# Re-paced background computation of the later modulation vectors, spread over the input projections and the output projection

A Trainium2 kernel in Tile, reviewed for correctness before it was run.

## The reference

~~~python
import math
import numpy as np
import jax
import jax.numpy as jnp
from jax import lax
D_MODEL = 2048
BATCH = 1
SEQ = 256
DEPTH = 1
CTX_LEN = 256
GRID_W = 64
MIX = D_MODEL
N_GROUPS = 4
GROUP = MIX // N_GROUPS
CHUNK = 64
EPS = 1e-6
GLA_HEADS = 4
GLA_DV = GROUP // GLA_HEADS
GLA_DK = GLA_DV // 2
GLA_LR = 16
GLA_TAU = 16.0
GDN_HEADS = 4
GDN_DK = GROUP // GDN_HEADS
GDN_DV = GDN_DK
CONV_W = 3
RW_HEAD = 64
RW_HEADS = GROUP // RW_HEAD
RW_DECAY_LR = 32
RW_A_LR = 32
RW_GATE_LR = 96
RW_DECAY_SCALE = math.exp(-0.5)
RW_GN_EPS = 64e-5
FFN = -(-(8 * D_MODEL) // (3 * 256)) * 256
PROJ_WIDTHS = (
    GLA_HEADS * GLA_DK, GLA_HEADS * GLA_DK, GROUP, GROUP, GLA_LR,
    3 * GROUP, GROUP, 2 * GDN_HEADS, 2 * GDN_HEADS,
    GROUP, GROUP, GROUP,
    3 * GROUP, RW_DECAY_LR + RW_A_LR, RW_GATE_LR,
)
PROJ = sum(PROJ_WIDTHS)
kernel_name = 'hybrid_parallel_groups_flow_block'
def _rmsnorm(x, g):
    xf = x.astype(jnp.float32)
    y = xf * lax.rsqrt(jnp.mean(xf * xf, axis=-1, keepdims=True) + EPS)
    return (y * g.astype(jnp.float32)).astype(x.dtype)
def _rms_heads(o, g):
    return o * lax.rsqrt(jnp.mean(o * o, axis=-1, keepdims=True) + EPS) * g
def _group_norm(y, w, bias):
    mu = jnp.mean(y, axis=-1, keepdims=True)
    var = jnp.mean(jnp.square(y - mu), axis=-1, keepdims=True)
    yn = (y - mu) * lax.rsqrt(var + RW_GN_EPS)
    return yn.reshape(y.shape[:-2] + (-1,)) * w + bias
def _l2norm(x):
    return x * lax.rsqrt(jnp.sum(x * x, axis=-1, keepdims=True) + EPS)
def _heads(t, n_heads):
    return t.reshape(t.shape[:-1] + (n_heads, t.shape[-1] // n_heads))
def _flip(t):
    return jnp.flip(t, axis=1)
def _to_chunks(t):
    return t.reshape((t.shape[0], t.shape[1] // CHUNK, CHUNK) + t.shape[2:])
def _conv3_rows(x, w, row_len):
    b, t, ch = x.shape
    rows = t // row_len
    xp = jnp.pad(x.reshape(b, rows, row_len, ch), ((0, 0), (0, 0), (1, 1), (0, 0)))
    y = xp[:, :, :-2] * w[0] + xp[:, :, 1:-1] * w[1] + xp[:, :, 2:] * w[2]
    return y.reshape(b, t, ch)
def _token_shift(x, mu):
    prev = jnp.pad(x, ((0, 0), (1, 0), (0, 0)))[:, :-1]
    return x + (prev - x) * mu
def _gla_scan(q, k, v, log_f, s0):
    b, t, h, dv = v.shape
    q, k, v, log_f = (_to_chunks(a) for a in (q, k, v, log_f))
    cum = jnp.cumsum(log_f, axis=2)
    last = cum[:, :, -1:]
    q_dec = q * jnp.exp(cum)
    k_inv = k * jnp.exp(-cum)
    k_end = k * jnp.exp(last - cum)
    lower = jnp.tril(jnp.ones((CHUNK, CHUNK), bool))
    att = jnp.where(lower, jnp.einsum('bnihd,bnjhd->bnhij', q_dec, k_inv), 0.0)
    o_intra = jnp.einsum('bnhij,bnjhv->bnihv', att, v)
    d_state = jnp.einsum('bnjhd,bnjhv->nbhdv', k_end, v)
    chunk_decay = jnp.moveaxis(jnp.exp(last[:, :, 0]), 1, 0)
    def step(s, inp):
        dec, ds = inp
        return dec[..., None] * s + ds, s
    s_fin, s_start = lax.scan(step, s0, (chunk_decay, d_state))
    o_inter = jnp.einsum('bnihd,nbhdv->bnihv', q_dec, s_start)
    return (o_intra + o_inter).reshape(b, t, h, dv), s_fin
def _gdn_scan(q, k, v, log_a, beta, s0):
    b, t, h, dv = v.shape
    dk = q.shape[-1]
    hm = lambda a: jnp.moveaxis(_to_chunks(a), 3, 2)
    q, k, v, log_a, beta = (hm(a) for a in (q, k, v, log_a, beta))
    q = q * dk ** -0.5
    cum = jnp.cumsum(log_a, axis=-1)
    lower = jnp.tril(jnp.ones((CHUNK, CHUNK), bool))
    strict = jnp.tril(jnp.ones((CHUNK, CHUNK), bool), -1)
    decay = jnp.exp(jnp.where(lower, cum[..., :, None] - cum[..., None, :], -jnp.inf))
    kk = jnp.einsum('bnhid,bnhjd->bnhij', k, k)
    lmat = jnp.where(strict, beta[..., None] * kk * decay, 0.0) + jnp.eye(CHUNK, dtype=kk.dtype)
    rhs = jnp.concatenate([v * beta[..., None], k * (beta * jnp.exp(cum))[..., None]], axis=-1)
    sol = lax.linalg.triangular_solve(lmat, rhs, left_side=True, lower=True, unit_diagonal=True)
    u, w = sol[..., :dv], sol[..., dv:]
    a_qk = jnp.einsum('bnhid,bnhjd->bnhij', q, k) * decay
    k_end = k * jnp.exp(cum[..., -1:] - cum)[..., None]
    chunk_decay = jnp.exp(cum[..., -1])
    cm = lambda a: jnp.moveaxis(a, 1, 0)
    def step(s, inp):
        u_i, w_i, ke_i, dec_i = inp
        v_new = u_i - jnp.einsum('bhcd,bhdv->bhcv', w_i, s)
        s_next = dec_i[..., None, None] * s + jnp.einsum('bhcd,bhcv->bhdv', ke_i, v_new)
        return s_next, (s, v_new)
    s_fin, (s_start, v_new) = lax.scan(step, s0, (cm(u), cm(w), cm(k_end), cm(chunk_decay)))
    o = (jnp.einsum('bnhcd,nbhdv->bnhcv', q * jnp.exp(cum)[..., None], s_start)
         + jnp.einsum('bnhij,nbhjv->bnhiv', a_qk, v_new))
    return jnp.moveaxis(o, 2, 3).reshape(b, t, h, dv), s_fin
def _rwkv7_scan(r, w, k, v, kk, a, s0):
    tm = lambda t: jnp.moveaxis(t, 1, 0)
    def step(s, inp):
        r_t, w_t, k_t, v_t, kk_t, a_t = inp
        sa = jnp.einsum('bhvk,bhk->bhv', s, kk_t)
        s = (s * w_t[:, :, None, :] - sa[..., None] * (kk_t * a_t)[:, :, None, :]
             + v_t[..., None] * k_t[:, :, None, :])
        return s, jnp.einsum('bhvk,bhk->bhv', s, r_t)
    s_fin, y = lax.scan(step, s0, tuple(tm(t) for t in (r, w, k, v, kk, a)))
    return tm(y), s_fin
def _rwkv7_direction(p_rkv, p_wa, s0, mu_rkv, mu_wa, w0, w2, a0, a2, k_k, k_a, r_k):
    x_rkv = _token_shift(p_rkv, mu_rkv)
    x_wa = _token_shift(p_wa, mu_wa)
    r, k, v = jnp.split(x_rkv, 3, axis=-1)
    w_lo, a_lo = jnp.split(x_wa, [RW_DECAY_LR], axis=-1)
    decay = jnp.exp(-RW_DECAY_SCALE * jax.nn.sigmoid(w0 + jnp.tanh(w_lo) @ w2))
    a = jax.nn.sigmoid(a0 + a_lo @ a2)
    kk = _l2norm(_heads(k * k_k, RW_HEADS))
    k = k * (1.0 + (a - 1.0) * k_a)
    r, k, v, a, decay = (_heads(t, RW_HEADS) for t in (r, k, v, a, decay))
    y, s_fin = _rwkv7_scan(r, decay, k, v, kk, a, s0)
    bonus = jnp.sum(r * k * r_k, axis=-1, keepdims=True) * v
    return y, bonus, s_fin
def _mix(n, row_len, init, lp):
    b, t, _ = n.shape
    offs = tuple(int(o) for o in np.cumsum(PROJ_WIDTHS)[:-1])
    (g_q, g_k, g_v, g_r, g_lo, d_qkv, d_z, d_a, d_b, c_b, c_c, c_h, r_rkv, r_wa, r_g) = jnp.split(
        (n @ lp['w_in']).astype(jnp.float32), offs, axis=-1)
    q = _heads(g_q, GLA_HEADS) * GLA_DK ** -0.5
    k = _heads(g_k, GLA_HEADS)
    v = _heads(g_v, GLA_HEADS)
    log_f = [_heads(jax.nn.log_sigmoid(g_lo @ lp['gla_a_up'][i] + lp['gla_a_b'][i]) / GLA_TAU, GLA_HEADS)
             for i in range(2)]
    o_f, s_gla_f = _gla_scan(q, k, v, log_f[0], init[0])
    o_b, s_gla_b = _gla_scan(_flip(q), _flip(k), _flip(v), _flip(log_f[1]), init[1])
    y_gla = _rms_heads(o_f + _flip(o_b), lp['gla_norm_g']) * jax.nn.silu(_heads(g_r, GLA_HEADS))
    qkv = jax.nn.silu(_conv3_rows(d_qkv, lp['gdn_conv'], row_len))
    q, k, v = (_heads(a, GDN_HEADS) for a in jnp.split(qkv, 3, axis=-1))
    q, k = _l2norm(q), _l2norm(k)
    log_a = -jnp.exp(lp['gdn_a_log']) * jax.nn.softplus(d_a.reshape(b, t, 2, GDN_HEADS) + lp['gdn_dt_bias'])
    beta = jax.nn.sigmoid(d_b.reshape(b, t, 2, GDN_HEADS))
    o_f, s_gdn_f = _gdn_scan(q, k, v, log_a[:, :, 0], beta[:, :, 0], init[2])
    o_b, s_gdn_b = _gdn_scan(_flip(q), _flip(k), _flip(v), _flip(log_a[:, :, 1]), _flip(beta[:, :, 1]), init[3])
    y_gdn = _rms_heads(o_f + _flip(o_b), lp['gdn_norm_g']) * jax.nn.silu(_heads(d_z, GDN_HEADS))
    y_sc = c_b * _conv3_rows(c_c * c_h, lp['sc_conv'], row_len)
    def dir_args(i):
        return (lp['rw_mu_rkv'][i], lp['rw_mu_wa'][i], lp['rw_w0'][i], lp['rw_w2'][i],
                lp['rw_a0'][i], lp['rw_a2'][i], lp['rw_kk'], lp['rw_ka'], lp['rw_rk'])
    y_f, bo_f, s_rw_f = _rwkv7_direction(r_rkv, r_wa, init[4], *dir_args(0))
    y_b, bo_b, s_rw_b = _rwkv7_direction(_flip(r_rkv), _flip(r_wa), init[5], *dir_args(1))
    y_rw = (_group_norm(y_f + _flip(y_b), lp['rw_gn_w'], lp['rw_gn_b'])
            + (bo_f + _flip(bo_b)).reshape(b, t, GROUP))
    y_rw = y_rw * (jax.nn.sigmoid(r_g) @ lp['rw_g2'])
    y = jnp.concatenate([y_gla.reshape(b, t, GROUP), y_gdn.reshape(b, t, GROUP), y_sc, y_rw],
                        axis=-1).astype(n.dtype)
    return y @ lp['w_out'], (s_gla_f, s_gla_b, s_gdn_f, s_gdn_b, s_rw_f, s_rw_b)
def _modulation(cond, w, bias):
    m = jax.nn.silu(cond) @ w + bias
    return [a[:, None, :] for a in jnp.split(m, 6, axis=-1)]
def _modnorm(h, g, shift, scale):
    return _rmsnorm(h, g) * (1.0 + scale) + shift
def _swiglu(h, w_gu, w_down):
    gate, up = jnp.split(h @ w_gu, 2, axis=-1)
    return (jax.nn.silu(gate) * up) @ w_down
def _zero_states(b):
    z = lambda h, d1, d2: jnp.zeros((b, h, d1, d2), jnp.float32)
    return (z(GLA_HEADS, GLA_DK, GLA_DV), z(GLA_HEADS, GLA_DK, GLA_DV),
            z(GDN_HEADS, GDN_DK, GDN_DV), z(GDN_HEADS, GDN_DK, GDN_DV),
            z(RW_HEADS, RW_HEAD, RW_HEAD), z(RW_HEADS, RW_HEAD, RW_HEAD))
def setup_inputs(seed: int = 0) -> dict:
    key = jax.random.key(seed)
    keys = iter(jax.random.split(key, 48))
    def nrm(shape, std):
        return std * jax.random.normal(next(keys), shape, jnp.float32)
    def uni(shape, lo, hi):
        return jax.random.uniform(next(keys), shape, jnp.float32, lo, hi)
    L, D = DEPTH, D_MODEL
    dt = jnp.exp(uni((L, 2, GDN_HEADS), math.log(1e-3), math.log(1e-1)))
    return {
        'x': nrm((BATCH, SEQ, D), 1.0),
        'c': nrm((BATCH, D), 1.0),
        'ctx': nrm((BATCH, CTX_LEN, D), 1.0),
        'c_ctx': nrm((D,), 1.0),
        'ada_w': nrm((L, D, 6 * D), 0.5 * D ** -0.5),
        'ada_b': nrm((L, 6 * D), 0.02),
        'norm1_g': 1.0 + nrm((L, D), 0.02),
        'norm2_g': 1.0 + nrm((L, D), 0.02),
        'w_in': nrm((L, D, PROJ), D ** -0.5),
        'w_out': nrm((L, MIX, D), MIX ** -0.5),
        'gla_a_up': nrm((L, 2, GLA_LR, GLA_HEADS * GLA_DK), GLA_LR ** -0.5),
        'gla_a_b': nrm((L, 2, GLA_HEADS * GLA_DK), 0.5),
        'gla_norm_g': 1.0 + nrm((L, GLA_DV), 0.02),
        'gdn_conv': nrm((L, CONV_W, 3 * GROUP), 0.5),
        'gdn_a_log': jnp.log(uni((L, 2, GDN_HEADS), 1.0, 16.0)),
        'gdn_dt_bias': dt + jnp.log(-jnp.expm1(-dt)),
        'gdn_norm_g': 1.0 + nrm((L, GDN_DV), 0.02),
        'sc_conv': nrm((L, CONV_W, GROUP), 0.5),
        'rw_mu_rkv': uni((L, 2, 3 * GROUP), 0.0, 1.0),
        'rw_mu_wa': uni((L, 2, RW_DECAY_LR + RW_A_LR), 0.0, 1.0),
        'rw_w0': uni((L, 2, GROUP), -2.0, 2.0),
        'rw_w2': nrm((L, 2, RW_DECAY_LR, GROUP), RW_DECAY_LR ** -0.5),
        'rw_a0': nrm((L, 2, GROUP), 0.5),
        'rw_a2': nrm((L, 2, RW_A_LR, GROUP), RW_A_LR ** -0.5),
        'rw_g2': nrm((L, RW_GATE_LR, GROUP), RW_GATE_LR ** -0.5),
        'rw_kk': 0.85 + nrm((L, GROUP), 0.02),
        'rw_ka': 1.0 + nrm((L, GROUP), 0.02),
        'rw_rk': nrm((L, RW_HEADS, RW_HEAD), 0.1),
        'rw_gn_w': 1.0 + nrm((L, GROUP), 0.02),
        'rw_gn_b': nrm((L, GROUP), 0.02),
        'ffn_w_gu': nrm((L, D, 2 * FFN), D ** -0.5),
        'ffn_w_down': nrm((L, FFN, D), FFN ** -0.5),
        'final_g': 1.0 + nrm((D,), 0.02),
    }
def reference(x, c, ctx, c_ctx, ada_w, ada_b, norm1_g, norm2_g, w_in, w_out,
              gla_a_up, gla_a_b, gla_norm_g, gdn_conv, gdn_a_log, gdn_dt_bias, gdn_norm_g,
              sc_conv, rw_mu_rkv, rw_mu_wa, rw_w0, rw_w2, rw_a0, rw_a2, rw_g2, rw_kk, rw_ka,
              rw_rk, rw_gn_w, rw_gn_b, ffn_w_gu, ffn_w_down, final_g):
    h_x, h_c = x, ctx
    zero = _zero_states(x.shape[0])
    for l in range(DEPTH):
        lp = dict(w_in=w_in[l], w_out=w_out[l], gla_a_up=gla_a_up[l], gla_a_b=gla_a_b[l],
                  gla_norm_g=gla_norm_g[l], gdn_conv=gdn_conv[l], gdn_a_log=gdn_a_log[l],
                  gdn_dt_bias=gdn_dt_bias[l], gdn_norm_g=gdn_norm_g[l], sc_conv=sc_conv[l],
                  rw_mu_rkv=rw_mu_rkv[l], rw_mu_wa=rw_mu_wa[l], rw_w0=rw_w0[l], rw_w2=rw_w2[l],
                  rw_a0=rw_a0[l], rw_a2=rw_a2[l], rw_g2=rw_g2[l], rw_kk=rw_kk[l], rw_ka=rw_ka[l],
                  rw_rk=rw_rk[l], rw_gn_w=rw_gn_w[l], rw_gn_b=rw_gn_b[l])
        m_x = _modulation(c, ada_w[l], ada_b[l])
        m_c = _modulation(c_ctx[None, :], ada_w[l], ada_b[l])
        o_c, ctx_states = _mix(_modnorm(h_c, norm1_g[l], m_c[0], m_c[1]), h_c.shape[1], zero, lp)
        o_x, _ = _mix(_modnorm(h_x, norm1_g[l], m_x[0], m_x[1]), GRID_W, ctx_states, lp)
        h_x = h_x + m_x[2] * o_x
        h_x = h_x + m_x[5] * _swiglu(_modnorm(h_x, norm2_g[l], m_x[3], m_x[4]), ffn_w_gu[l], ffn_w_down[l])
        if l < DEPTH - 1:
            h_c = h_c + m_c[2] * o_c
            h_c = h_c + m_c[5] * _swiglu(_modnorm(h_c, norm2_g[l], m_c[3], m_c[4]), ffn_w_gu[l], ffn_w_down[l])
    return _rmsnorm(h_x, final_g)
_first_inputs = setup_inputs
def setup_inputs(seed=0):
    import zlib
    import numpy as np
    out = dict(_first_inputs(seed))
    spreads = {}
    factors = {}
    for name, (base, spread) in spreads.items():
        noise = np.random.default_rng([zlib.crc32(name.encode()), seed]).standard_normal(out[name].shape)
        drawn = base * np.exp(spread * noise) if base else spread * noise
        out[name] = jnp.asarray(drawn.astype(out[name].dtype))
    for name, factor in factors.items():
        out[name] = (out[name] * factor).astype(out[name].dtype)
    return out
_narrow_inputs = setup_inputs
def setup_inputs(seed=0):
    out = dict(_narrow_inputs(seed))
    wider = {'c_ctx': 3.8,
     'norm1_g': 7.64,
     'norm2_g': 10.91,
     'gla_a_up': 5.05,
     'gla_norm_g': 12.0,
     'gdn_a_log': 7.71,
     'gdn_norm_g': 12.0,
     'rw_mu_wa': 3.7,
     'rw_w2': 5.25,
     'rw_a0': 3.36,
     'rw_kk': 12.0,
     'rw_ka': 12.0,
     'rw_gn_w': 12.0,
     'rw_gn_b': 12.0,
     'final_g': 3.09}
    for name, times in wider.items():
        mean = out[name].mean()
        out[name] = (mean + times * (out[name] - mean)).astype(out[name].dtype)
    return out
_drawn_inputs = setup_inputs
def setup_inputs(seed=0):
    import zlib
    import numpy as np
    out = dict(_drawn_inputs(seed))
    spreads = {}
    factors = {'gla_a_b': 4.317, 'rw_w0': 3.187, 'rw_kk': 7.438, 'rw_gn_w': 2.84, 'rw_gn_b': 2.765}
    for name, (base, spread) in spreads.items():
        noise = np.random.default_rng([zlib.crc32(name.encode()), seed]).standard_normal(out[name].shape)
        drawn = base * np.exp(spread * noise) if base else spread * noise
        out[name] = jnp.asarray(drawn.astype(out[name].dtype))
    for name, factor in factors.items():
        out[name] = (out[name] * factor).astype(out[name].dtype)
    return out
~~~

## The kernel before

This version passed the check below.

Parts that the change does not touch are left out, as marked.

~~~python
import math
from contextlib import ExitStack
import numpy as np
import concourse.bass as bass
import concourse.tile as tile
from concourse import mybir
from concourse._compat import with_exitstack
F32 = mybir.dt.float32
F32R = mybir.dt.float32r
AF = mybir.ActivationFunctionType
ALU = mybir.AluOpType
PSUM = bass.MemoryType.PSUM
DRAM = bass.MemoryType.DRAM
P = 128
D = 2048
KT = D // P
T = 256
FFN = 5632
FT = FFN // P
EPS = 1e-6
GN_EPS = 64e-5
RW_S = math.exp(-0.5)
RW_M = 32.0 * RW_S
BIG = 1.0e30
NR, ND = 4, 1
OFF = dict(g_q=0, g_k=256, g_v=512, g_r=1024, g_lo=1536, d_q=1552, d_k=2064, d_v=2576, d_z=3088,
           d_a=3600, c_b=3616, c_c=4128, c_h=4640, r_r=5152, r_k=5664, r_v=6176, r_wa=6688, r_g=6720)
SMALLS = ((OFF["g_lo"], 32, 0), (OFF["d_a"], 32, 32), (OFF["r_wa"], 64, 64))
ORDER = ("rw0:-50 pd3 pd2:550 pd1 gd0:650 pg0 gd1 pg1:-150 XX0 rw1 gl0 gd3 rw3 gd2:500 gl1:400 "
         "rw2:-150 PD0 PR0:-200 XX1 GD0:-100 RW0:50 PR1 PD3 PD1:150 RW1 PR2:350 PR3:-750 "
         "GD1 RW2 PD2:-1100 GD2:200 RW3 YY0:-450 GD3 PG1 PG0:-350 SC0:-250 GL0:50 GL1:-150 "
         "SC2:-3400 SC3:150 SC1 FF0").split()
LEVS = (16, 32, 64)
TILES = ([("small", 0)] + [(n, i) for n, k in (
    ("r_k", 4), ("r_v", 4), ("r_r", 4), ("d_k", 4), ("d_v", 4), ("d_q", 4), ("d_z", 4), ("g_k", 2), ("g_q", 2),
    ("g_v", 4), ("g_r", 4), ("r_g", 1), ("c_c", 4), ("c_h", 4), ("c_b", 4)) for i in range(k)])
TIDX = {t: i for i, t in enumerate(TILES)}
RUNS = [(n, NR) for n in ("r_k", "r_v")] + [(n, ND) for n in ("d_k", "d_v")]
EARLY = [(n, i) for n, k in RUNS for i in range(k)]
NE = len(EARLY) + 1
def _const_array():
    parts, off, n = [], {}, 0
    def add(name, a):
        nonlocal n
        off[name] = n
        parts.append(np.ascontiguousarray(a, dtype=np.float32))
        n += a.shape[1]
    i = np.arange(P)[:, None]
    j = np.arange(P)[None, :]
    add("ident", (i == j))
    for b in LEVS:
        add(f"lev{b}", (i // (2 * b) == j // (2 * b)) & (i // b != j // b))
    add("onesbd", (i // 64 == j // 64))
    i64, j64 = np.arange(P)[:, None] % 64, np.arange(64)[None, :]
    add("istack", (i64 == j64))
    add("strict0", (i64 > j64))
    add("strict1", (i64 < j64))
    one = np.ones((P, 64))
    add("caus0", np.concatenate([one, (i64 <= j64)], 1))
    add("caus1", np.concatenate([one, (i64 >= j64)], 1))
    add("dl0", np.where(j < i, 0.0, -BIG))
    add("dl1", np.where(j > i, 0.0, -BIG))
    add("at0", np.where(i <= j, 0.0, -BIG))
    add("at1", np.where(i >= j, 0.0, -BIG))
    add("id16", np.arange(P)[:, None] % 16 == np.arange(16)[None, :])
    add("blk16", np.arange(P)[:, None] // 16 == np.arange(8)[None, :])
    add("ones16", i // 16 == j // 16)
    q = i % 16
    add("row8", np.where(q < 8, q, 15 - q) == np.arange(8)[None, :])
    add("half", np.concatenate([q < 8, q >= 8], 1))
    add("side", np.concatenate([i // 16 % 2 == 0, i // 16 % 2 == 1], 1))
    add("id16r", np.arange(P)[:, None] % 16 == 15 - np.arange(16)[None, :])
    r = np.arange(32)[None, :]
    add("esel", ((i - 32) == r // 4))
    add("csel", (i % 32) == 1 - np.arange(2)[None, :])
    return np.concatenate(parts, 1), off
CONSTS, COFF = _const_array()
NCONST = CONSTS.shape[1]
def _param_layout():
    off, n = {}, 0
    for name, k in (("c", 16), ("cc", 16), ("n1g", 16), ("n2g", 16), ("adab", 96),
                    ("mu", 24), ("mus", 2), ("w0", 8), ("a0", 8), ("kk", 4), ("ka", 4), ("rk", 4),
                    ("gnw", 4), ("gnb", 4), ("conv", 36), ("scconv", 12), ("ab", 4), ("glag", 1),
                    ("gdng", 1), ("dtb", 1), ("alog", 1)):
        off[name] = n
        n += k
    return off, n
POFF, NPAR = _param_layout()
def _pack_params(a):
    out = np.zeros((P, NPAR), np.float32)
    def put(name, v):
        v = np.asarray(v)
        cols = v.reshape(-1, P).T
        out[:, POFF[name]:POFF[name] + cols.shape[1]] = cols
    put("c", a["c"]); put("cc", a["c_ctx"])
    put("n1g", a["norm1_g"]); put("n2g", a["norm2_g"]); put("adab", a["ada_b"])
    put("mu", a["rw_mu_rkv"]); put("w0", a["rw_w0"]); put("a0", a["rw_a0"])
    put("kk", a["rw_kk"]); put("ka", a["rw_ka"]); put("rk", a["rw_rk"])
    put("gnw", a["rw_gn_w"]); put("gnb", a["rw_gn_b"])
    put("conv", a["gdn_conv"]); put("scconv", a["sc_conv"]); put("ab", a["gla_a_b"])
    put("glag", a["gla_norm_g"]); put("gdng", a["gdn_norm_g"])
    out[64:128, POFF["mus"]:POFF["mus"] + 2] = np.asarray(a["rw_mu_wa"]).reshape(2, 64).T
    out[32:40, POFF["dtb"]] = np.asarray(a["gdn_dt_bias"]).reshape(8)
    out[32:40, POFF["alog"]] = np.asarray(a["gdn_a_log"]).reshape(8)
    return out
def _pack_small(a):
    out = np.zeros((P, 3072), np.float32)
# ... lines 108 to 131 left out
def block_kernel(ctx: ExitStack, tc: tile.TileContext, x, cx, ada_first, ada_later, ada_b, w_in, w_early, w_out,
                 w_gu, w_down, final_g, consts, params, small, out):
    nc = tc.nc
    V, A, G, TE = nc.vector, nc.scalar, nc.gpsimd, nc.tensor
# ... lines 136 to 140 left out
    def mk(pool, shape, tag, bufs=None, dt=F32):
        pool = sub.get(tag[:3], pool) if pool is sub.get("mx") else pool
        return pool.tile(list(shape), dt, tag=tag, name=nm(tag), bufs=bufs)
# ... lines 144 to 150 left out
    def tt(o, a, b, op, e=None):
        (e or V).tensor_tensor(out=o, in0=a, in1=b, op=op)
    def ts(o, a, s1, op0, s2=None, op1=None, e=None):
        if s2 is None:
            (e or V).tensor_scalar(out=o, in0=a, scalar1=s1, scalar2=None, op0=op0)
        else:
            (e or V).tensor_scalar(out=o, in0=a, scalar1=s1, scalar2=s2, op0=op0, op1=op1)
    def stt(o, a, s, b, op0, op1, e=None):
        (e or V).scalar_tensor_tensor(out=o, in0=a, scalar=s, in1=b, op0=op0, op1=op1)
    def mm(o, l, r, start=True, stop=True):
        return TE.matmul(o, l, r, start=start, stop=stop)
# ... lines 162 to 166 left out
    MUL, ADD, SUB, MIN, MAX = ALU.mult, ALU.add, ALU.subtract, ALU.min, ALU.max
    keep = ctx.enter_context(tc.tile_pool(name="keep", bufs=1))
    dram = ctx.enter_context(tc.tile_pool(name="scr", bufs=1, space=DRAM))
    wpool = ctx.enter_context(tc.tile_pool(name="wpool", bufs=1))
# ... lines 171 to 187 left out
    def wraw():
        return mk(wp[0], [P, wp[1]], "wraw", wp[3])
    def split(raw, who, pool=None):
        n = 2 if pool else wp[2]
        h = mk(pool or wp[0], [P, wp[1]], "wh", n, F32R)
        l = mk(pool or wp[0], [P, wp[1]], "wl", n, F32R)
        n = 2 if wp[1] == 1024 else 1
        w = wp[1] // n
# ... lines 196 to 213 left out
    def ada_sum(acc, raw, kt):
        if kt == 0:
            ts(acc, raw, sc[:, 0, 0:1], MUL)
        else:
            stt(acc, raw, sc[:, kt, 0:1], acc, MUL, ADD)
    def ada_pieces(ci, bank_of, tmp):
        st = {}
        def piece(q, kt):
            if kt == 0:
                st["acc"] = mk(tmp, [P, 512], "ada", 1)
            with tc.high_priority():
                raw = wraw()
                r0 = (((ci - 2) * 4 + q) * KT + kt) * P
                nc.sync.dma_start(raw, ada_later[r0:r0 + P, :])
            ada_sum(st["acc"], raw, kt)
        def finish(q):
            acc = st["acc"]
            if ci == 2:
                ps = bank_of([P, 512])
                mm(ps, ones, acc)
                row = wraw()
                nc.sync.dma_start(row[0:1], ada_b[0:1, ci * D + q * 512: ci * D + (q + 1) * 512])
                tt(row[0:1], ps[0:1, :], row[0:1], ADD)
                nc.sync.dma_start(gate_dram[0:1, q * 512:(q + 1) * 512], row[0:1])
                return
            ps = bank_of([P, 4])
            for b in range(4):
                mm(ps[:, b:b + 1], acc[:, b * P:(b + 1) * P], ones[:, 0:1])
            t = (modB if ci == 3 else modA)[:, 2, 4 * q:4 * q + 4]
            tt(t, ps, pc("adab", ci * 16 + 4 * q, 4), ADD)
            if ci == 4:
                stt(t, t, 1.0, pc("n2g", 4 * q, 4), ADD, MUL)
        return [f for q in range(4) for f in [lambda q=q, kt=kt: piece(q, kt) for kt in range(KT)] +
# ... lines 247 to 253 left out
    XR = {}
# ... lines 255 to 261 left out
    kp = mix.enter_context(tc.tile_pool(name="kp", bufs=1, reuse_waits="tile"))
    C = mk(kp, [P, NCONST - P], "consts")
# ... lines 264 to 288 left out
    nT = tc.tile_pool(name="nT", bufs=1, side="right")
# ... lines 290 to 294 left out
    hd = hand.enter_context(tc.tile_pool(name="hand", bufs=1, side="right", reuse_waits="tile"))
    sm0 = mk(hd, [P, T], "sm0")
    HAND = {}
    with ExitStack() as st:
        s0 = st.enter_context(tc.tile_pool(name="s0", bufs=1))
        ps0 = st.enter_context(tc.tile_pool(name="ps0", bufs=1, space=PSUM))
# ... lines 301 to 327 left out
        with tc.tile_pool(name="s1", bufs=1, reuse_waits="tile") as s1:
# ... lines 329 to 331 left out
        s2 = st.enter_context(tc.tile_pool(name="s2", bufs=1, reuse_waits="tile"))
# ... lines 333 to 402 left out
            f()
    def row_products(acc, aH, aL, wh, wl, first, last, j):
        ah, al = aH[:, j * P:(j + 1) * P], aL[:, j * P:(j + 1) * P]
        mm(acc[j], ah, wh, first, False)
        mm(acc[j], ah, wl, False, False)
        mm(acc[j], al, wh, False, last)
    Y = mk(dram, [16, P, T], "Yd")
    with mix:
        z64 = mk(kp, [P, T], "z64")
        V.memset(z64, 1.0)
        V.memset(z64[:, 0:T:64], 0.0)
        def runsum(o, i, d, z):
            V.tensor_tensor_scan(out=o[:, ::1 - 2 * d], data0=z, data1=i[:, ::1 - 2 * d], initial=0.0,
                                 op0=MUL, op1=ADD)
        om_mu = mk(kp, [P, 24], "om_mu")
        ts(om_mu, pc("mu", 0, 24), -1.0, MUL, 1.0, ADD)
        om_mus = mk(kp, [P, 2], "om_mus")
        ts(om_mus, pc("mus", 0, 2), -1.0, MUL, 1.0, ADD)
        om_ka = mk(kp, [P, 4], "om_ka")
        ts(om_ka, pc("ka", 0, 4), -1.0, MUL, 1.0, ADD)
        nea = mk(kp, [P, 1], "nea")
        act(nea, pc("alog"), AF.Exp)
        ts(nea, nea, -1.0, MUL)
        SD = {}
        def put_state(key, t):
            SD[key] = mk(dram, [P, P], "sd_" + "_".join(map(str, key)))
            A.dma_start(SD[key], t)
        def get_state(key, tag):
            t = mk(mx, [P, P], tag, 2)
            nc.sync.dma_start(t, SD[key])
            return t
        pb = mix.enter_context(tc.tile_pool(name="pb", bufs=1, space=PSUM))
        mx = mix.enter_context(tc.tile_pool(name="mx", bufs=1, reuse_waits="tile"))
        sub["mx"] = mx
        cur = ["b"]
        def PB(shape, tag="e"):
            tag = tag if tag == "big" else tag + cur[0]
            return mk(pb, shape, tag, 2 if tag in ("big", "ea", "eb") else 1)
        def token_scale(ss, tag, tmp):
            rB = PB([P, T], tag)
            for j in range(2):
                r = mk(mx, [P, 1], "r", 2)
                V.tensor_reduce(out=r, in_=ss[j], axis=mybir.AxisListType.X, op=ADD)
                rsqrt(r, r, 1.0 / D, "eps")
                dg = tmp()[:, :P]
                ts(dg, ident, r, MUL)
                mm(rB[:, j * P:(j + 1) * P], ones, dg)
            return rB
        def load_nT():
            cur[0] = "b"
            ss = [mk(mx, [P, 4], f"ss{j}", 1) for j in range(2)]
            for j in range(2):
                for b in range(4):
                    raw = wraw()
                    nc.sync.dma_start(raw, x[j * P:(j + 1) * P, b * 512:(b + 1) * 512])
                    A.activation(raw, raw, AF.Square, accum_out=ss[j][:, b:b + 1])
            rB = t1("y_o", 2)
            acopy(rB, token_scale(ss, "e", lambda: t1("xs", 2)))
            H, L = [], []
            for kt in range(KT):
                h = mk(nT, [P, T], f"nh{kt}", 1, F32R)
                l = mk(nT, [P, T], f"nl{kt}", 1, F32R)
                n = t1("xs", 2)
                n2 = n.rearrange("p (j c) -> p j c", j=2)
                nc.sync.dma_start(n2, x[:, kt * P:(kt + 1) * P].rearrange("(j p) c -> p j c", p=P))
                pt = PB([P, T], "big")
                for j in range(2):
                    TE.transpose(pt[:, j * P:(j + 1) * P], n2[:, j], ident)
                b = modB[:, 1, kt:kt + 1]
                stt(n, pt, modA[:, 1, kt:kt + 1], rB, MUL, MUL)
                act(h, n, AF.Identity, bias=b)
                stt(l, n, b, h.bitcast(F32), ADD, SUB)
                H.append(h)
                L.append(l)
            return H, L
        feed = []
        def proj(nHL, which):
            r0 = TIDX[which] * P
            H, L = nHL
            ps = PB([P, T], "big")
            for hf in range(4):
                with tc.high_priority():
                    raw = wraw()
                    nc.sync.dma_start(raw, w_in[r0:r0 + P, hf * 512:(hf + 1) * 512])
                    wh, wl = split(raw, V)
                for f in feed[:1]:
                    f()
                del feed[:1]
                for k in range(4):
                    kt = hf * 4 + k
                    a, b = wh[:, k * P:(k + 1) * P], wl[:, k * P:(k + 1) * P]
                    mm(ps, a, H[kt], kt == 0, False)
                    mm(ps, a, L[kt], False, False)
                    mm(ps, b, H[kt], False, kt == KT - 1)
            return ps
        def pcol(nHL, name, i):
            return proj(nHL, (name, i))
        def t1(tag, bufs=1):
            return mk(mx, [P, T], tag, bufs)
        def spill(nHL, name, i, s=1):
            t = t1("xs", 2)
            acopy(t, pcol(nHL, name, i))
            dst = mk(dram, [P, T], f"xr{s}_{name}{i}")
            nc.sync.dma_start(dst, t)
            XR[s, name, i] = dst
        def fetch(name, i, tag, bufs=1, s=1):
            t = t1(tag, bufs)
            if (s, name, i) in XR:
                nc.sync.dma_start(t, XR[s, name, i])
            else:
                G.tensor_copy(t, HAND[name])
            return t
        def sigmoid(o):
            act(o, o, AF.Exp, scale=-1.0)
            act(o, o, AF.Ln, bias=cst["one"])
            act(o, o, AF.Exp, scale=-1.0)
        def silu_to(o, z, tag):
            tmp = t1(tag, 1)
            ts(tmp, z, -87.0, MAX)
            sigmoid(tmp)
            tt(o, z, tmp, MUL)
        def unit_groups(lowers):
            groups = {}
            for u, low in enumerate(lowers):
                groups.setdefault(low, []).append(u)
            return groups
        def small_inverses(nL, lowers):
            iv = "iv" + cur[0]
            groups = unit_groups(lowers)
            dq = mk(mx, [P, 4, 32], iv + "Q", 1)
            for q in range(4):
                sl = slice(32 * q, 32 * q + 32)
                acopy(dq[sl], nL[sl, :, sl])
            dg = mk(mx, [P, 4, 16], iv + "D", 1)
            ts(dg, dq[:, :, 0:16], even, MUL)
            stt(dg, dq[:, :, 16:32], odd, dg, MUL, ADD)
            dx = mk(mx, [P, 4, 15], iv + "d", 1)
            for low, us in groups.items():
                us_ = slice(us[0], us[-1] + 1)
                a, b = (dg[:, us_, 0:15], dg[:, us_, 14::-1]) if low else (dg[:, us_, 1:16], dg[:, us_, 15:0:-1])
                ts(dx[:, us_], b, lo8, MUL)
                stt(dx[:, us_], a, hi8, dx[:, us_], MUL, ADD)
            sel = mk(mx, [P, 4, 8, 15], iv + "R", 1)
            tt(sel, bcast(dx, 2, 8), row8.unsqueeze(1).unsqueeze(3).to_broadcast([P, 4, 8, 15]), MUL)
            pr = PB([P, 480])
            mm(pr, ones16, sel.rearrange("p u i j -> p (u i j)"))
            bc_ = mk(mx, [P, 4, 8, 15], iv + "C", 1)
            acopy(bc_.rearrange("p u i j -> p (u i j)"), pr)
            Xc = mk(mx, [P, 4, 16], iv + "Xc", 2)
            for low, us in groups.items():
                G.tensor_copy(Xc[:, us[0]:us[-1] + 1], bcast(id16 if low else id16r, 1, len(us)))
            w_ = mk(mx, [P, 4, 16], iv + "w", 1)
            for st in range(15):
                n = i = 15 - st
                e = bc_[:, :, st, 0:n] if i >= 8 else bc_[:, :, i, 14:14 - n:-1]
                tt(w_[:, :, 0:n], e, Xc[:, :, i:i + 1].to_broadcast([P, 4, n]), MUL)
                tt(Xc[:, :, 0:n], Xc[:, :, 0:n], w_[:, :, 0:n], ADD)
            return Xc
        def inverse(nL, Xc, levels, lowers, rhs=None, out=None, w=P):
            iv = "iv" + cur[0]
            idb = bcast(ident, 1, 4)
            X = mk(mx, [P, 4, P], iv + "X", 2)
            for low, us in unit_groups(lowers).items():
# ... lines 566 to 570 left out
            XT = mk(mx, [P, 4, P], *nxt)
# ... lines 572 to 575 left out
            for b in levels:
# ... lines 577 to 598 left out
                W = mk(mx, [P, 4, P], iv + "W", 1)
# ... lines 600 to 604 left out
                if not last and (rhs is None or b != levels[-2]):
# ... lines 606 to 610 left out
                    XT = XTn
                acopy(Xn, px)
                X = Xn
# ... lines 614 to 732 left out
        def rwkv(p, s, raw, sm):
            com = {}
            def front(d, v):
# ... lines 736 to 763 left out
                KK, LM = bd[0].next(), bdLM.next()
# ... lines 765 to 768 left out
                BK = v["BK"] = mk(mx, [P, 4, 2, 64], "rw_BK", 1)
# ... lines 770 to 781 left out
            def mid(d, v):
                cur[0] = "a"
                lo = 1 if d == 0 else 0
                KK, BK = v["KK"], v["BK"]
                NB, KB, VB = (r.next() for r in bd[1:])
# ... lines 787 to 791 left out
                if s == 1:
                    r = t1("rw_r")
                    shift(r, com["r"], d * 12 + p, d)
                    IR = v["IR"] = mk(mx, [P, 4, 2, 64], "rw_IR", 1)
# ... lines 796 to 831 left out
            def back(d, v):
# ... lines 833 to 835 left out
                KH, EB = bdKh.next(), bdE.next()
                if s == 1 and d == 0:
                    com["y"] = t1("rw_y")
                F = mk(mx, [P, 4, P], "rw_F", 1)
# ... lines 840 to 855 left out
                if s == 1:
                    Q = mk(mx, [P, 4, 64], "rw_Q", 1)
                    tt(Q, pe[:, :, 64:P], v["IR"][:, :, 1, :], ADD)
                S = get_state(("rw", p, d), f"rw_S{d}") if s == 1 else None
                order = (0, 1, 2, 3) if d == 0 else (3, 2, 1, 0)
                yc = c64(com["y"]) if s == 1 else None
                for n, c in enumerate(order):
                    pc_ = PB([P, 64 + P], "l")
                    po, pS = pc_[:, :64], pc_[:, 64:]
                    if n < 3 or s == 0:
                        mm(pS, f2(KH[:, c]), vt[:, c], True, S is None)
                        if S is not None:
# ... lines 868 to 871 left out
                    if n < 3 or s == 0:
                        S = mk(mx, [P, P], f"rw_S{d}", 2)
# ... lines 874 to 914 left out
        def gdn(h, s, raw, sm):
# ... lines 916 to 971 left out
            def mid():
                cur[0] = "b"
                tok = com["tok"]
                R = com["R"] = mk(mx, [P, 4, 2, P], "gd_R", 1)
# ... lines 976 to 1001 left out
            def back():
# ... lines 1003 to 1005 left out
                X = inverse(com["nL"], com["Xc"], (16, 32, 64), lowers)
                Fb = mk(mx, [P, 4, 2, P], "gd_Fb", 1)
                Fg = mk(mx, [P, 4, 2, P], "gd_Fg", 1)
                EQ = mk(mx, [P, 4, 2, P], "gd_R", 1)
# ... lines 1010 to 1032 left out
                for d in range(2):
                    S = get_state(("gd", h, d), f"gd_S{d}") if s == 1 else None
                    for n, c in enumerate((0, 1) if d == 0 else (1, 0)):
                        u = d * 2 + c
                        pc_ = PB([P, 2, P], "l")
                        go = s == 0 or n == 0
                        if go:
                            mm(pc_[:, 1], Fb[:, u, 0], tok[:, 2 + c], True, S is None)
# ... lines 1041 to 1045 left out
                        if go:
                            S = mk(mx, [P, P], f"gd_S{d}", 2)
# ... lines 1048 to 1069 left out
        def gla(p, s, raw, sm):
            cur[0] = "b"
            k, pvs = raw["k"], raw["v"]
            if s == 1:
# ... lines 1074 to 1083 left out
                QB, KI, KE, AB = bd
# ... lines 1085 to 1098 left out
            for d in range(2):
# ... lines 1100 to 1107 left out
                if s == 0:
# ... lines 1109 to 1122 left out
                    S = mk(mx, [P, P], f"gd_S{d}", 2)
# ... lines 1124 to 1151 left out
                S = get_state(("gl", p, d), f"gd_S{d}")
                for n, c in enumerate((0, 1, 2, 3) if d == 0 else (3, 2, 1, 0)):
# ... lines 1154 to 1158 left out
                    if n < 3:
                        Sn = mk(mx, [P, P], f"gd_S{d}", 2)
                        stt(Sn, S, last[:, c:c + 1], pc_[:, 1], MUL, ADD)
                        S = Sn
                    yc = y[:, c].rearrange("p h j -> p (h j)")
                    if d == 0:
                        acopy(yc, pc_[:, 0])
                    else:
                        tt(yc, yc, pc_[:, 0], ADD)
            if s == 0:
                return
            f4 = lambda t: t.rearrange("p c h j -> p (c h j)")
            sq = mk(mx, [P, 512], "gd_tok", 2)
            act(sq, f4(y), AF.Square)
            pn = PB([P, 512], "l")
            mm(pn, ones, sq)
            rsqrt(sq, pn, 1.0 / P, "eps")
            stt(f4(y), f4(y), pc("glag"), sq, MUL, MUL)
            for hh in range(2):
                zg = t1("gd_q")
                silu_to(zg, raw["r"][hh](), "gd_v")
                yo = t1("y_o", 2)
                tt(c64(yo), y[:, :, hh, :], c64(zg), MUL)
                put_y(2 * p + hh, yo)
        def short_conv(t, nHL):
            cc_ = t1("xs", 2)
            acopy(cc_, pcol(nHL, "c_c", t))
            pr = t1("xs", 2)
            tt(pr, pcol(nHL, "c_h", t), cc_, MUL)
            o = cc_
            conv(o, pr, [pc("scconv", tap * 4 + t) for tap in range(3)], 1)
            yo = t1("sc_y", 2)
            tt(yo, pcol(nHL, "c_b", t), o, MUL)
            put_y(8 + t, yo)
        def rw(p, s):
            def raw():
                got = (dict(k=first["r_k"], v=first["r_v"]) if p + s == 0 else
                       dict(k=fetch("r_k", p, "rw_kraw", 2, s), v=fetch("r_v", p, "rw_vraw", 2, s)))
                if s == 1:
                    got.update(r=fetch("r_r", p, "rw_rraw", 1), g=rg)
                return got
            rwkv(p, s, raw, sms[s])
        def gd(h, s):
            def raw():
                got = (dict(k=first["d_k"], v=first["d_v"]) if h + s == 0 else
                       dict(k=fetch("d_k", h, "gd_rk", 1, s), v=fetch("d_v", h, "gd_rv", 1, s)))
                if s == 1:
                    got.update(q=fetch("d_q", h, "gd_rq"), z=lambda: fetch("d_z", h, "gd_rk"))
                return got
            gdn(h, s, raw, sms[s])
        def gl(p, s):
            finish("b")
            raw = dict(k=fetch("g_k", p, "gd_rk", 1, s),
                       v=[fetch("g_v", 2 * p + hh, ("gd_rv", "gd_c")[hh], 1, s) for hh in range(2)])
            if s == 1:
                raw.update(q=fetch("g_q", p, "gd_rq"),
                           r=[lambda hh=hh: fetch("g_r", 2 * p + hh, ("gd_rv", "gd_c")[hh]) for hh in range(2)])
            gla(p, s, raw, sms[s])
        def park(names, s=1):
            for n, i in names:
                spill(nHL, n, i, s)
        rws = ExitStack()
        for key, name, stack in (("gd_", "gd", mix), ("ivb", "ivb", mix), ("iva", "iva", rws), ("rw_", "rw", rws)):
            sub[key] = stack.enter_context(tc.tile_pool(name=name, bufs=1, reuse_waits="tile"))
        dkv = ("d_k", "d_v")
        gnames = [[("g_k", 0), ("g_v", 0), ("g_v", 1)], [("g_k", 1), ("g_v", 2), ("g_v", 3)]]
        gmore = [[("g_q", 0), ("g_r", 0), ("g_r", 1)], [("g_q", 1), ("g_r", 2), ("g_r", 3)]]
        sms = [smalls(sm0), None]
        first = {n: fetch(n, 0, t, b, 0) for n, t, b in
                 (("r_k", "rw_kraw", 2), ("r_v", "rw_vraw", 2), ("d_k", "gd_rk", 1), ("d_v", "gd_rv", 1))}
        hand.close()
        rings = rws.enter_context(tc.tile_pool(name="rings", bufs=1, reuse_waits="tile"))
        bdLM = Ring(rings, "bdLM", [P, 4, 2, 2, 64], 2)
        bdKh = Ring(rings, "bdKh", [P, 4, 2, 64], 1)
        bdE = Ring(rings, "bdE", [P, 4, 2, 64], 1)
        for ci in (3, 4, 2):
            feed += ada_pieces(ci, lambda shape: mk(pb, shape, "big", 2), mx)
        nHL = H0, L0
        rg = None
        for tok in ORDER:
            st, _, ofs = tok.partition(":")
            with tc.high_priority(offset=int(ofs)) if ofs else ExitStack():
                c, low = int(st[-1]), st[:2].lower()
                s = int(st[0].isupper())
                if low == "pr":
                    park([(n, c) for n in ("r_k", "r_v", "r_r")[:2 + s] if s or (n, c) not in EARLY], s)
                elif low == "pd":
                    park([(n, c) for n in (dkv, dkv + ("d_q", "d_z"))[s] if s or (n, c) not in EARLY], s)
                elif low == "pg":
                    park(gnames[c] + (gmore[c] if s else []), s)
                elif low == "xx":
                    if c == 0:
                        nHL = load_nT()
                        smx = t1("rgate")
                        acopy(smx, proj(nHL, ("small", 0)))
                    else:
                        sms[1] = smalls(smx)
                        prg = pcol(nHL, "r_g", 0)
                        rg, tmp = t1("rgate"), t1("gd_k")
                        logsig(rg, prg, tmp)
                        act(rg, rg, AF.Exp)
                elif low == "ff":
                    for f in feed:
                        f()
                    del feed[:]
                elif low == "sc":
                    short_conv(c, nHL)
                elif low == "yy":
                    finish("a")
                    rws.close()
                    yp = mix.enter_context(tc.tile_pool(name="yp", bufs=1, reuse_waits="tile"))
                    yH, yL = ([mk(yp, [P, T], f"y{n}{i}", 1, F32R) for i in range(16)] for n in "HL")
                    yt += [yH, yL]
                else:
                    dict(gd=gd, rw=rw, gl=gl)[low](c, s)
        finish("b")
        nscope.close()
        post = ctx.enter_context(tc.tile_pool(name="post", bufs=1, side="right", reuse_waits="tile"))
        h1 = mk(post, [P, 2, D], "h1")
        for j in range(2):
            nc.sync.dma_start(h1[:, j], x[j * P:(j + 1) * P, :])
        g2 = mk(yp, [P, D], "g2")
        gate_bc(0, g2)
        for i in parked:
            yr = mk(yp, [P, T], "yr", 3)
            nc.sync.dma_start(yr, Y[i])
            acopy(yH[i], yr)
            tt(yL[i], yr, yH[i].bitcast(F32), SUB)
        ss = [mk(yp, [P, 4], f"ss{j}", 1) for j in range(2)]
        order = (12, 13, 14, 15, 4, 5, 6, 7, 8, 9, 10, 11, 0, 1, 2, 3)
        def wout(b, kts, acc):
            for kt in kts:
                with tc.high_priority():
                    raw = wraw()
                    nc.sync.dma_start(raw, w_out[(b * KT + kt) * P:(b * KT + kt + 1) * P, :])
                    wh, wl = split(raw, V)
                for j in range(2):
                    row_products(acc, yH[kt], yL[kt], wh, wl, kt == order[0], kt == order[-1], j)
        def residual(b, acc):
            sl = slice(b * 512, (b + 1) * 512)
            for j in range(2):
                t = mk(yp, [P, 512], "prt", 2)
                tt(t, acc[j], g2[:, sl], MUL)
                tt(h1[:, j, sl], h1[:, j, sl], t, ADD)
                A.activation(t, h1[:, j, sl], AF.Square, accum_out=ss[j][:, b:b + 1])
        def accs(tag):
            return [PB([P, 512], tag) for _ in range(2)]
        cur[0] = "a"
        acc = [accs("big"), accs("e")]
        for b in range(2):
            wout(b, order[:12], acc[b])
        for b in range(2):
            wout(b, order[12:], acc[b])
            residual(b, acc[b])
        for b in range(2, 4):
            acc = accs("big" if b == 2 else "e")
            wout(b, order, acc)
            residual(b, acc)
        n2p = ExitStack()
        n2 = n2p.enter_context(tc.tile_pool(name="n2p", bufs=1, side="right", reuse_waits="tile"))
        N2 = [mk(n2, [P, 2, T], f"n2{kt}", 1, F32R) for kt in range(KT)]
        cur[0] = "b"
        rB = mk(yp, [P, T], "yr", 3)
        acopy(rB, token_scale(ss, "l", lambda: mk(yp, [P, T], "yr", 3)))
        cur[0] = "a"
        for k2 in range(KT // 2):
            pt = PB([P, 2, T], ("big", "l", "big", "e", "e")[k2 % 5])
            for kk in range(2):
                kt = 2 * k2 + kk
                for j in range(2):
                    TE.transpose(pt[:, kk, j * P:(j + 1) * P], h1[:, j, kt * P:(kt + 1) * P], ident)
            nn = mk(yp, [P, 512], "prt", 2).rearrange("p (k t) -> p k t", k=2)
            for kk in range(2):
                kt = 2 * k2 + kk
                b = modB[:, 2, kt:kt + 1]
                n, h, l = nn[:, kk], N2[kt][:, 0], N2[kt][:, 1]
                stt(n, pt[:, kk], modA[:, 2, kt:kt + 1], rB, MUL, MUL)
                act(h, n, AF.Identity, bias=b)
                if kt % 3 != 2:
                    stt(l, n, b, h.bitcast(F32), ADD, SUB)
                else:
                    ts(n, n, b, ADD, e=G)
                    tt(l, n, h.bitcast(F32), SUB, e=G)
    narrow, wide = wp[:], [ctx.enter_context(tc.tile_pool(name="wpool2", bufs=1, reuse_waits="tile")), 1024, 2, 4]
    ps2 = ctx.enter_context(tc.tile_pool(name="ps2", bufs=1, space=PSUM, reuse_waits="tile"))
    p3 = ctx.enter_context(tc.tile_pool(name="p3", bufs=1, reuse_waits="tile"))
    hH = mk(p3, [P, FT, T], "hH", 1, F32R)
    hL = mk(p3, [P, FT, T], "hL", 1, F32R)
    gacc = [mk(narrow[0], [P, 512], t, narrow[2]) for t in ("wh", "wh", "wl", "wl")]
    def gate_piece(i):
        kt, q = divmod(i, 4)
        raw = mk(narrow[0], [P, 512], "wraw", narrow[3])
        r0 = ((3 * 4 + q) * KT + kt) * P
        nc.sync.dma_start(raw, ada_later[r0:r0 + P, :])
        ada_sum(gacc[q], raw, kt)
    gate_todo = list(range(4 * KT))
    for f in range(FT):
        if f > 1:
            for i in gate_todo[:2]:
                gate_piece(i)
            del gate_todo[:2]
        pg = [mk(ps2, [P, 2, T], "acc", 8) for _ in range(2)]
        for k0, nk, bufs in ((0, 8, wide), (8, 4, narrow), (12, 4, narrow)) if f == 0 else ((0, 8, wide), (8, 8, wide)):
            w = []
            wp[:] = bufs
            for u in range(2):
                r0 = (f * 2 + u) * P
                with tc.high_priority():
                    raw = wraw()
                    nc.sync.dma_start(raw, w_gu[r0:r0 + P, k0 * P:(k0 + nk) * P])
                    w.append(split(raw, V))
            ku = [(k, u) for u in range(2) for k in range(nk)]
            for k, u in sorted(ku) if f == 0 else ku:
                kt = k0 + k
                a, b = (t[:, k * P:(k + 1) * P] for t in w[u])
                col_products(pg[u], a, b, N2[kt], kt == 0, kt == KT - 1)
        ga, up = (mk(p3, [P, T], t, 2) for t in ("ga", "up"))
        sg = mk(p3, [P, T], "sg", 2)
        for t, p in ((ga, pg[0]), (up, pg[1])):
            acopy(t, p[:, 1])
            tt(t, p[:, 0], t, ADD)
        silu = act(ga, ga, AF.Silu)
        tt(sg, ga, up, MUL)
        acopy(hH[:, f], sg)
        tt(hL[:, f], sg, hH[:, f].bitcast(F32), SUB, e=G)
    n2p.close()
    p5 = ctx.enter_context(tc.tile_pool(name="p5", bufs=1, side="right", reuse_waits="tile"))
    with tc.issue_after(silu.ins):
        A.preload_act_table_set("natural_log_exp_and_others")
    g5 = mk(p5, [P, D], "g5")
    nc.sync.dma_start(g5, ada_b[0, 5 * D:6 * D].partition_broadcast(P))
    for q in range(4):
        ps = mk(ps2, [P, 512], "acc", 8)
        mm(ps, ones, gacc[q])
# ... lines 1393 to 1397 left out
    for b in range(4):
# ... lines 1399 to 1401 left out
        for k2 in range(FT // 2):
            tail = b == 3 and k2 >= FT // 2 - 4
            with tc.high_priority():
                raw = wraw()
                r0 = (b * (FT // 2) + k2) * P
                nc.sync.dma_start(raw, w_down[r0:r0 + P, :])
                wh, wl = split(raw, V, p5 if tail and len(kept) < 2 else None)
            if tail:
                kept.append((k2, wh, wl))
# ... lines 1411 to 1445 left out
def kernel(**inputs):
# ... lines 1447 to 1450 left out
    aps = [nc.dram_tensor("in_" + k, v.shape, mybir.dt.from_np(v.dtype), kind="ExternalInput").ap()
           for k, v in arrays.items()]
    o = nc.dram_tensor("out_0", (T, D), F32, kind="ExternalOutput").ap()
# ... lines 1454 to 1458 left out
~~~

## The change

The later modulation vectors (the first residual gate, then the shift and scale of the second norm) are built from a queue of small pieces hidden under projection work. This version thins the queue early on, with one piece every third weight slab for the first 160 slabs and one per slab afterwards. The gate now comes first because it is needed first. The pieces for the second norm may spill into the output-projection loop, where each weight slab takes one more, and whatever is left is drained before the second norm starts.

~~~diff
--- before.py
+++ after.py
@@ -28,9 +28,9 @@
 SMALLS = ((OFF["g_lo"], 32, 0), (OFF["d_a"], 32, 32), (OFF["r_wa"], 64, 64))
 ORDER = ("rw0:-50 pd3 pd2:550 pd1 gd0:650 pg0 gd1 pg1:-150 XX0 rw1 gl0 gd3 rw3 gd2:500 gl1:400 "
          "rw2:-150 PD0 PR0:-200 XX1 GD0:-100 RW0:50 PR1 PD3 PD1:150 RW1 PR2:350 PR3:-750 "
          "GD1 RW2 PD2:-1100 GD2:200 RW3 YY0:-450 GD3 PG1 PG0:-350 SC0:-250 GL0:50 GL1:-150 "
-         "SC2:-3400 SC3:150 SC1 FF0").split()
+         "SC2:-3400 SC3:150 SC1").split()
 LEVS = (16, 32, 64)
 TILES = ([("small", 0)] + [(n, i) for n, k in (
     ("r_k", 4), ("r_v", 4), ("r_r", 4), ("d_k", 4), ("d_v", 4), ("d_q", 4), ("d_z", 4), ("g_k", 2), ("g_q", 2),
     ("g_v", 4), ("g_r", 4), ("r_g", 1), ("c_c", 4), ("c_h", 4), ("c_b", 4)) for i in range(k)])
@@ -474,9 +474,13 @@
                 stt(l, n, b, h.bitcast(F32), ADD, SUB)
                 H.append(h)
                 L.append(l)
             return H, L
-        feed = []
+        feed, count = [], [0]
+        def take():
+            for f in feed[:1]:
+                f()
+            del feed[:1]
         def proj(nHL, which):
             r0 = TIDX[which] * P
             H, L = nHL
             ps = PB([P, T], "big")
@@ -484,11 +488,11 @@
                 with tc.high_priority():
                     raw = wraw()
                     nc.sync.dma_start(raw, w_in[r0:r0 + P, hf * 512:(hf + 1) * 512])
                     wh, wl = split(raw, V)
-                for f in feed[:1]:
-                    f()
-                del feed[:1]
+                count[0] += 1
+                if count[0] > 160 or count[0] % 3 == 0:
+                    take()
                 for k in range(4):
                     kt = hf * 4 + k
                     a, b = wh[:, k * P:(k + 1) * P], wl[:, k * P:(k + 1) * P]
                     mm(ps, a, H[kt], kt == 0, False)
@@ -1230,9 +1234,9 @@
         rings = rws.enter_context(tc.tile_pool(name="rings", bufs=1, reuse_waits="tile"))
         bdLM = Ring(rings, "bdLM", [P, 4, 2, 2, 64], 2)
         bdKh = Ring(rings, "bdKh", [P, 4, 2, 64], 1)
         bdE = Ring(rings, "bdE", [P, 4, 2, 64], 1)
-        for ci in (3, 4, 2):
+        for ci in (2, 3, 4):
             feed += ada_pieces(ci, lambda shape: mk(pb, shape, "big", 2), mx)
         nHL = H0, L0
         rg = None
         for tok in ORDER:
@@ -1291,8 +1295,9 @@
                 with tc.high_priority():
                     raw = wraw()
                     nc.sync.dma_start(raw, w_out[(b * KT + kt) * P:(b * KT + kt + 1) * P, :])
                     wh, wl = split(raw, V)
+                take()
                 for j in range(2):
                     row_products(acc, yH[kt], yL[kt], wh, wl, kt == order[0], kt == order[-1], j)
         def residual(b, acc):
             sl = slice(b * 512, (b + 1) * 512)
@@ -1313,8 +1318,10 @@
         for b in range(2, 4):
             acc = accs("big" if b == 2 else "e")
             wout(b, order, acc)
             residual(b, acc)
+        while feed:
+            take()
         n2p = ExitStack()
         n2 = n2p.enter_context(tc.tile_pool(name="n2p", bufs=1, side="right", reuse_waits="tile"))
         N2 = [mk(n2, [P, 2, T], f"n2{kt}", 1, F32R) for kt in range(KT)]
         cur[0] = "b"
~~~

## The check

The check is the build for the chip, then a run in the instruction-level simulator with its race detector on. The run must end, and the outputs must be finite and agree with the reference within bounds. The ways it can end:

A. it passes
B. a data race: two accesses to the same memory (SBUF, PSUM or DRAM) that nothing orders, a PSUM bank conflict among them
C. a semaphore race: a wait that different increments can meet, or an increment or clear that is not ordered with a wait and can change what the wait sees
D. deadlock or hang: instructions wait on each other for ever, whether the build finds the cycle, the simulator stops, or the run times out
E. NaN or inf turns up in an output or on the way
F. wrong values: finite, but they differ from the reference by more than the check allows
G. a read of memory that was never written or still holds another tile's data, or an access out of bounds
H. the build refuses the kernel: no space, an operand or instruction that the hardware rules do not allow, or a check of the builder such as low-precision accumulation
I. the chip stops the program with an error

## The review, before the run

**Queue counts.** Each chunk gives 4 × (16 pieces + 1 finish) = 68 entries, so 204 in all. After the queue is filled, `proj` runs 13 times for the context (6 for `pd`, 6 for `pg`, 1 small). It runs 53 times for x (16 `PD`, 12 `PR`, 1 `r_g`, 12 `PG`, 12 `SC`). That is 66 calls and 264 slabs. Takes are 53 (multiples of 3 up to 160) + 104 = 157, so 47 entries remain when `wout` begins. `wout` offers 64 takes, and the final `while feed` finds nothing.

**Data order.** Chunk 2 ends at take 68, near slab 175, so `gate_dram` is written before `gate_bc(0, g2)`. `modB[:, 2]` and `modA[:, 2]` are finished in code order before the second-norm loop reads them. Safe.

**Lifetimes.** `mx`, `pb` and `wpool` are still open during `wout`. `sc` is used even later by `gate_piece`. No closed pool is touched. Safe.

**Finishes inside `proj`.** One `big` tile is the live projection and the finish takes the other, as before the change. Safe.

**Numerics and indices.** The formulas and the row offset `((ci - 2) * 4 + q) * KT + kt` are unchanged. Safe.

**PSUM tag `big` in `wout`.** This is the doubtful place. The tags are `big`×2, `ea`×2, `eb`×2, `la` and `lb`, which fills the eight banks that the Trainium skill's PSUM page gives. `acc = [accs("big"), accs("e")]` puts block 0's two accumulators in both `big` slots. They stay there through `wout(0, order[:12])`, `wout(1, order[:12])` and `wout(0, order[12:])`, until `residual(0, acc[0])`. In take numbers, that is takes 1 to 28.

A finish also needs `big`: `ps = bank_of([P, 4])`. Entry 158 is chunk 4, q=1, kt=4, so finish(q=1) is entry 170, which is take 13. That is the first slab of block 1, with both `big` slots held. Its matmuls cannot start until `residual(0)` releases one.

**What waits behind that finish.** `st["acc"] = mk(tmp, [P, 512], "ada", 1)` has one slot. Take 14 (q=2, kt=0) wants a new `ada` tile. The old one is released only after finish(q=1) has read it with `mm(ps[:, b:b + 1], acc...)`. So every `ada_sum` from take 14 on is stuck, and each holds a loaded `wraw` tile.

Those `wraw` tiles share one tag with the `w_out` slabs, in code order and interleaved one to one. The last slab of block 0 belongs to take 28, and 14 stuck modulation raws (takes 14 to 27) come before it. Loading it needs at least 15 `wraw` slots.

With fewer slots the cycle closes:
- the slab waits for a `wraw` slot;
- the slots wait for `ada_sum`;
- `ada_sum` waits for `ada`;
- `ada` waits for finish(q=1);
- finish(q=1) waits for `big`;
- `big` waits for `residual(0)`;
- `residual(0)` waits for the slab.

Reordering other ready work does not help, because each link is a wait for a slot or for data. High priority on the loads only fills the ring faster.

The depth `wp[3]` is not shown. Fifteen slots of [128, 512] fp32 would be 30 KiB per partition in a kernel that packs SBUF tightly, and the wide version has four. A depth of 15 is unlikely.

**Other finishes.** q=2 ends at take 30, after `residual(0)`, when `big` is free. q=3 ends at take 47, inside block 2 with both `big` slots held, but it is the last entry, so nothing queues behind it. Only take 13 bites. The old version drained everything at `FF0`, before the accumulators were taken.

**Races.** Tile generates the semaphores and slot waits, and nothing here bypasses them.

**Least trust:** `take()` in `wout`, with finishes drawing on tag `big`.

Chances: A 9%, B 1%, C 1%, D 84%, E 1%, F 1%, G 1%, H 2%, I 0%.

Forecast: D.

## The result

The version deadlocked.

~~~text
DeadlockException: Deadlock detected!
Tile big_3342_14138 (needed by I-14139, InstMatmult from kernel.py::161) is waiting for a slot of tag 'big' of pool 'pb' (bufs=2); all of that tag's slots are held by big_3287_13948, big_3288_13949.
Tile ada_3346_14157 (needed by I-14160, InstTensorScalarPtr from kernel.py::155) is waiting for a slot of tag 'ada' of pool 'mx' (bufs=1); all of that tag's slots are held by ada_3263_13831.
Tile wraw_3368_14242 (needed by I-14243, InstDMACopy from kernel.py::1297) is waiting for a slot of tag 'wraw' of pool 'wpool' (bufs=6); all of that tag's slots are held by wraw_3347_14158, wraw_3351_14173, wraw_3355_14188, wraw_3359_14203, wraw_3363_14218, wraw_3367_14233.
If the tiles on a line above must be live at the same time, raise bufs= for their tag or give some of them another tag.
  line 1461, in kernel: with tile.TileContext(nc) as tc:
~~~

## The repair

A later version passed the same check. Against the failing version:

~~~diff
--- before.py
+++ after.py
@@ -469,19 +469,19 @@
                 for j in range(2):
                     TE.transpose(pt[:, j * P:(j + 1) * P], n2[:, j], ident)
                 b = modB[:, 1, kt:kt + 1]
                 stt(n, pt, modA[:, 1, kt:kt + 1], rB, MUL, MUL)
                 act(h, n, AF.Identity, bias=b)
                 stt(l, n, b, h.bitcast(F32), ADD, SUB)
                 H.append(h)
                 L.append(l)
             return H, L
-        feed, count = [], [0]
+        feed, count, where = [], [0], ["big", 2]
         def take():
             for f in feed[:1]:
                 f()
             del feed[:1]
         def proj(nHL, which):
             r0 = TIDX[which] * P
             H, L = nHL
             ps = PB([P, T], "big")
             for hf in range(4):
@@ -1230,19 +1230,19 @@
         sms = [smalls(sm0), None]
         first = {n: fetch(n, 0, t, b, 0) for n, t, b in
                  (("r_k", "rw_kraw", 2), ("r_v", "rw_vraw", 2), ("d_k", "gd_rk", 1), ("d_v", "gd_rv", 1))}
         hand.close()
         rings = rws.enter_context(tc.tile_pool(name="rings", bufs=1, reuse_waits="tile"))
         bdLM = Ring(rings, "bdLM", [P, 4, 2, 2, 64], 2)
         bdKh = Ring(rings, "bdKh", [P, 4, 2, 64], 1)
         bdE = Ring(rings, "bdE", [P, 4, 2, 64], 1)
         for ci in (2, 3, 4):
-            feed += ada_pieces(ci, lambda shape: mk(pb, shape, "big", 2), mx)
+            feed += ada_pieces(ci, lambda shape: mk(pb, shape, *where), mx)
         nHL = H0, L0
         rg = None
         for tok in ORDER:
             st, _, ofs = tok.partition(":")
             with tc.high_priority(offset=int(ofs)) if ofs else ExitStack():
                 c, low = int(st[-1]), st[:2].lower()
                 s = int(st[0].isupper())
                 if low == "pr":
                     park([(n, c) for n in ("r_k", "r_v", "r_r")[:2 + s] if s or (n, c) not in EARLY], s)
@@ -1303,18 +1303,19 @@
             sl = slice(b * 512, (b + 1) * 512)
             for j in range(2):
                 t = mk(yp, [P, 512], "prt", 2)
                 tt(t, acc[j], g2[:, sl], MUL)
                 tt(h1[:, j, sl], h1[:, j, sl], t, ADD)
                 A.activation(t, h1[:, j, sl], AF.Square, accum_out=ss[j][:, b:b + 1])
         def accs(tag):
             return [PB([P, 512], tag) for _ in range(2)]
         cur[0] = "a"
+        where[:] = "lb", 1
         acc = [accs("big"), accs("e")]
         for b in range(2):
             wout(b, order[:12], acc[b])
         for b in range(2):
             wout(b, order[12:], acc[b])
             residual(b, acc[b])
         for b in range(2, 4):
             acc = accs("big" if b == 2 else "e")
             wout(b, order, acc)
~~~

## Which parts matter

Each of these was run through the same check:

- only the part of the repair at lines 478 to 478 (from `feed, count = [], [0]`) of the failing version: deadlocked, as before
- the repair without its part at lines 1239 to 1239 (from `feed += ada_pieces(ci, lambda shape: mk(pb, shape, "big", 2), mx)`) of the failing version: deadlocked, as before
- the repair without its part at lines 1312 to 1312 (from `acc = [accs("big"), accs("e")]`) of the failing version: deadlocked, as before

## Why

The fault lies in where the deferred pieces now run. Before the change, every slab of `proj` took one entry, so the queue was empty by slab 204 of 264, before the output projection took any accumulator, and `FF0` found nothing left. The new version drops `FF0`, thins the early takes, and adds `take()` to every slab of `wout`. The pieces still draw from `lambda shape: mk(pb, shape, "big", 2)`, and `acc = [accs("big"), accs("e")]` has just put block 0's accumulators in both `big` slots.

**Which piece meets the full tag.** The queue holds 3 × 68 = 204 entries. The 264 slabs of `proj` take 53 + 104 = 157, so 47 reach `wout`. Chunk 4 is entries 137 to 204, and finish(q=1) is entry 170, which is take 13 in `wout`.

The tile numbers agree. The accumulators are `big_3287`, `big_3288`, then two of tag `e`. Each of slabs 1 to 12 makes four tiles: raw, `wh`, `wl` and the piece's raw. Slab 13's raw is then 3291 + 48 = 3339, and its finish takes 3342, the `big` tile named as waiting.

**The cycle, in code order.**
- `big`: the holders were made before slab 1. Their last reader is `residual(0)`, after slab 28. The waiter, finish(q=1) at take 13, stands between the two.
- `ada`: the holder, `ada_3263`, is q=1's sum, begun in the last `proj` call. Its last reader is that stalled finish. The waiter is `ada_3346`, q=2's first piece, at take 14.
- `wraw`: the six holders, 3347 to 3367 in steps of four, are the raws of takes 14 to 19. Each waits for an `ada_sum` into the missing `ada` tile. The waiter, 3368, is slab 20's `w_out` load, from line 1297.

Block 0 needs slabs 25 to 28 before `residual(0)` can read it. Their raws come after slab 20's in the same tag, so they cannot load and the `big` slots never come free.

**The repair.** `where[:] = "lb", 1` moves the finishes made from that point on to tag `lb`. That tag is idle during `wout`, because `cur[0]` is "a" and the accumulators use `big` and `ea`. The lambda expands `*where` when it is called, so finishes inside `proj` still use `big`. Finish(q=1) no longer waits for block 0, and the chain has no first link. This is a cure: the finish gets a bank that nothing else holds, and no check is weakened. `lb` is next wanted by `token_scale(ss, "l", ...)`, after the queue has been drained.

All three parts belong to one mechanism. The definition of `where` alone deadlocks as before, since nothing reads it. Leaving out the line 1239 part deadlocks, since the lambda still names `big`. Leaving out the line 1312 part deadlocks, since `where` keeps its first value. The repair has no unrelated lines.

**Not settled.** No run gave `ada` a second slot or gave `wraw` a deeper ring. By the counts above, 15 `wraw` slots would let slab 28 load, because takes 14 to 27 hold 14. The order `(2, 3, 4)` plays no part in the cycle by reading, but this too was not run.

## On a chip

The build stops with the `DeadlockException`, so no program reaches a chip. The cycle is a true one in the kernel's own slot waits, so a program issued with these waits would hang; the Trainium skill's page "Debugging Trainium Hangs" lists an unsatisfiable set of waits as a cause of hangs, but no chip run is shown.

## The review in hindsight

The review was right, on letter and cause. The deciding step was counting the queue to the trip: "finish(q=1) is entry 170, which is take 13. That is the first slab of block 1, with both `big` slots held." It then followed the stall through `ada` and the shared `wraw` ring back to `residual(0)`. The tool names these three tags, and its tile numbers confirm take 13.

The depth of `wraw` was not printed. The review derived the depth that would be needed, 15, and judged it unlikely; the message gives 6. It also cleared take 47, which holds by reading: that finish would meet full `big` slots again, but nothing queues behind it.

There are two small flaws, without effect. It says that the old version drained everything at `FF0`, though one take per slab had emptied the queue of 204 by slab 204. It also counts the `small` projection among "13 times for the context". `smx` is projected after `nHL = load_nT()`, so it belongs to x: 12 and 54 calls, with the same total of 66.

## What to carry to other kernels

When background work moves into another loop, list the slots it draws and see whether the new host holds all slots of the same tag across the trips where that work runs. Count the queue to the trip, because what matters first is whether the tag is full at the trip where an entry needs it. Then follow what piles up behind it: a one-slot accumulator and a load ring shared with the host can turn one late tile into a cycle. Giving the moved work a PSUM tag that is idle in the new place removed the cycle here.
